# A change to a kernel

A Trainium2 kernel in Tile. Each change is traced through the code before it is run; then its result is given, and at the end why.

## The inputs

From the reference program:

~~~python
D_MODEL = 2048
BATCH = 1
SEQ = 256
DEPTH = 1
D_MIX = D_MODEL
ATTN_WIDTH = D_MIX // 2
SSM_WIDTH = D_MIX - ATTN_WIDTH
DIFF_HEAD_DIM = 64
N_DIFF_HEADS = ATTN_WIDTH // (2 * DIFF_HEAD_DIM)
SSM_GROUP = 16
N_SSM_GROUPS = SSM_WIDTH // SSM_GROUP
SSM_STATE = 64
D_FF = ((8 * D_MODEL) // 3 + 255) // 256 * 256
Q_BLOCK = 128
DT_MIN = 1e-3
DT_MAX = 1e-1
LN_EPS = 1e-5
RMS_EPS = 1e-5
DEEPNORM_ALPHA = (2 * DEPTH) ** 0.25
DEEPNORM_BETA = (8 * DEPTH) ** -0.25
FFN_RES_WEIGHT = 0.5
N_SUBLAYERS = 3
IN_COLS = 3 * ATTN_WIDTH + SSM_WIDTH
kernel_name = 'hymba_style_diffattn_s5_macaron_deepnorm_adaln'
~~~

The reference program's inputs, by name, type and shape:

~~~text
x: float32 [1, 256, 2048]
c: float32 [1, 2048]
w_cond: float32 [1, 2048, 18432]
b_cond: float32 [1, 18432]
ffn1_w1: float32 [1, 2048, 5632]
ffn1_w3: float32 [1, 2048, 5632]
ffn1_w2: float32 [1, 5632, 2048]
w_in: float32 [1, 2048, 4096]
lambda_q1: float32 [1, 64]
lambda_k1: float32 [1, 64]
lambda_q2: float32 [1, 64]
lambda_k2: float32 [1, 64]
subln_g: float32 [1, 128]
ssm_a_re: float32 [1, 64, 64]
ssm_a_im: float32 [1, 64, 64]
ssm_log_dt: float32 [1, 64]
ssm_b_re: float32 [1, 64, 64, 16]
ssm_b_im: float32 [1, 64, 64, 16]
ssm_c_re: float32 [1, 64, 16, 64]
ssm_c_im: float32 [1, 64, 16, 64]
ssm_d: float32 [1, 1024]
glu_w: float32 [1, 1024, 1024]
glu_b: float32 [1, 1024]
w_out: float32 [1, 2048, 2048]
ffn2_w1: float32 [1, 2048, 5632]
ffn2_w3: float32 [1, 2048, 5632]
ffn2_w2: float32 [1, 5632, 2048]
ln_g: float32 [1, 3, 2048]
ln_b: float32 [1, 3, 2048]
~~~

## The kernel

This version passes the check below. Parts that the changes do not touch are left out, as marked.

~~~python
import math
from contextlib import ExitStack
import numpy as np
import concourse.bass as bass
import concourse.tile as tile
from concourse import mybir
from concourse.masks import make_identity
F32 = mybir.dt.float32
F32R = mybir.dt.float32r
I32 = mybir.dt.int32
AF = mybir.ActivationFunctionType
ALU = mybir.AluOpType
AX = mybir.AxisListType
D = 2048
T = 256
F = 5632
NK = D // 128
NF = F // 128
ALPHA = 2.0 ** 0.25
EPS = 1e-5
LAMBDA_INIT = 0.8 - 0.6 * math.exp(0.0)
PIECES = ((0, 16), (16, 16), (32, 12))
NH = 8
NG = 32
# ... lines 25 to 41 stand in the diff
    def __init__(self, engine):
        self.engine, self.ops = engine, []
    def __getattr__(self, name):
        def call(out, *a, **k):
            n = 1
            for d in out.shape[1:]:
                n *= d
            self.ops.append((0.07 + n / 960.0, lambda: getattr(self.engine, name)(out, *a, **k)))
        return call
    def take(self):
        ops, self.ops = self.ops, []
        return ops
class Job:
    def __init__(self, mm, src, post=None, hold=False):
        self.mm, self.src, self.hold = mm, src, hold
        self.pre, self.post = [], [post] if post else []
def tile_layer(tc, A, out):
    nc = tc.nc
    V, S, PE, SP, GP = nc.vector, nc.scalar, nc.tensor, nc.sync, nc.gpsimd
    with ExitStack() as ctx:
        sb = ctx.enter_context(tc.tile_pool(name="sb", bufs=1))
        ring = ctx.enter_context(tc.tile_pool(name="ring", bufs=2))
        gvp = ctx.enter_context(tc.tile_pool(name="gvp", bufs=2))
        tmp = ctx.enter_context(tc.tile_pool(name="tmp", bufs=2))
        dram = ctx.enter_context(tc.tile_pool(name="dram", bufs=1, space=bass.MemoryType.DRAM))
        psp = ctx.enter_context(tc.tile_pool(name="psp", bufs=8, space=bass.MemoryType.PSUM))
        ctx.enter_context(tc.manual_schedule())
        def psum():
            return psp.tile([128, 512], F32, tag="ps", name="ps")
        def slab(name, dt=F32):
            return sb.tile([128, D], dt, tag="slab", name=name, bufs=NSLAB)
        def small(shape, name, bufs=2, dt=F32, tag=None):
            return tmp.tile(shape, dt, tag=tag or name, name=name, bufs=bufs)
        def w1(shape, name):
            return small(shape, name, 5, tag="w1")
        def w2(shape, name):
            return small(shape, name, 3, tag="w2")
        def cells(t):
            n = [0]
            def take(name=None, w=NG, dt=F32):
                n[0] += 1
                v = t[:, (n[0] - 1) * NG:(n[0] - 1) * NG + w]
                return v.bitcast(dt) if dt != F32 else v
            return take
        ident = sb.tile([128, 128], F32, tag="ident", name="ident")
        make_identity(nc, ident)
        ones = sb.tile([128, 128], F32, tag="ones", name="ones")
        V.memset(ones, 1.0)
        mask = sb.tile([128, 384], F32, tag="mask", name="mask")
        GP.memset(mask, 0.0)
        for c0 in (0, 256):
            GP.affine_select(out=mask[:, c0:c0 + 128], in_=mask[:, c0:c0 + 128], compare_op=ALU.is_ge, fill=NEG,
                             base=0, pattern=[[-1, 128]], channel_multiplier=1)
        shapes = dict(cT=(NK,), bcT=(9, NK), lngT=(3, NK), lnbT=(3, NK), s5a=(3, NG), s5d=(8,), glub=(8,), sublng=(1,))
        sizes = {k: int(np.prod(v)) for k, v in shapes.items()}
        cst = sb.tile([128, sum(sizes.values())], F32, tag="cst", name="cst")
        SP.dma_start(cst, A["cst"])
# ... lines 99 to 103 left out
        cT, bcT, lngT, lnbT, s5a, s5d, glub, sublng = (view[k] for k in shapes)
        lamv = w1([128, 4, 64], "lamv")
        SP.dma_start(lamv, A["lamv"].rearrange("(o a) b -> o a b", o=1).to_broadcast([128, 4, 64]))
# ... lines 107 to 109 left out
        growD = dram.tile([3, D], F32, tag="growD", name="growD")
        scrA = dram.tile([8, 128, 1536], F32, tag="scrA", name="scrA")
        scrB = dram.tile([8, 128, D], F32, tag="scrB", name="scrB")
# ... lines 113 to 115 left out
        st = {"gv_rate": 0.0, "s5_rate": 0.0, "gv_credit": 0.0, "s5_credit": 0.0}
        gv_order = [(u, kt) for u in UNITS for kt in range(NK)]
# ... lines 118 to 121 left out
        def gv_load(k):
            while gv_n["load"] < min(k, len(gv_order)):
                n = gv_n["load"]
                (kind, blk, i), kt = gv_order[n]
                t = gvp.tile([128, 1024], F32, tag="gv", name="gv", bufs=GVB)
                rows = A["w_cond"][kt * 128:(kt + 1) * 128]
                if kind == "p":
                    SP.dma_start(t.rearrange("p (b x) -> p b x", b=2), rows[:, blk * D:(blk + 2) * D]
                                 .rearrange("p (b q x) -> p b q x", b=2, q=4)[:, :, i, :])
                else:
                    SP.dma_start(t, rows[:, blk * D + i * 1024:blk * D + (i + 1) * 1024])
# ... lines 133 to 147 left out
                gv_end(u, st.pop("acc"))
        def gv_end(u, a):
            kind, blk, i = u
            if kind == "p":
                ks = slice(4 * i, 4 * i + 4)
                P = {}
                def total():
                    P["p"] = psum()
                    for j in range(8):
                        PE.matmul(P["p"][:, j:j + 1], a[:, j * 128:(j + 1) * 128], ones[:, 0:1], start=True, stop=True)
                def finish():
                    p, gs, bt = P.pop("p"), GS[blk][:, ks], BT[blk][:, ks]
                    V.scalar_tensor_tensor(out=gs, in0=p[:, 4:8], scalar=1.0, in1=bcT[:, blk + 1, ks],
                                           op0=ALU.add, op1=ALU.add)
                    if blk == 0:
                        V.tensor_tensor(bt, p[:, 0:4], bcT[:, blk, ks], op=ALU.add)
                    else:
                        sub = blk // 3 - 1
                        V.tensor_tensor(bt, lnbT[:, sub, ks], gs, op=ALU.mult)
                        V.tensor_tensor(bt, bt, bcT[:, blk, ks], op=ALU.add)
                        V.tensor_tensor(bt, bt, p[:, 0:4], op=ALU.add)
                        V.tensor_tensor(gs, gs, lngT[:, sub, ks], op=ALU.mult)
# ... lines 170 to 195 stand in the diff
                put(kx(st["U"][0], k), kx(st["U"][1], k), x[:, (k % 4) * T:(k % 4 + 1) * T],
                    GS[blk][:, k:k + 1], BT[blk][:, k:k + 1], k % 2)
        def gv_until(*key):
            while key not in st:
                if not any(stream.due.values()):
                    gv_step()
                stream.flush()
        def drain():
            st["gv_credit"] += st["gv_rate"]
            while st["gv_credit"] >= 1.0:
                st["gv_credit"] -= 1.0
                if gv_n["done"] < len(gv_order):
                    gv_step()
            st["s5_credit"] = min(st["s5_credit"], st["s5_rate"]) + st["s5_rate"]
            while bg5 and st["s5_credit"] > 0.0:
                cost, f = bg5.pop(0)
                f()
                st["s5_credit"] -= cost
        def drain_s5():
            while bg5:
                bg5.pop(0)[1]()
        phase = ExitStack()
        ctx.enter_context(phase)
        def open_phase(name):
            phase.close()
            st["ph"] = phase.enter_context(tc.tile_pool(name=name, bufs=2))
        def pslab(name):
            return st["ph"].tile([128, D], F32, tag="pslab", name=name)
        def vexp(V, o, x, take, n=NG):
            xc, k, r, p, q = (take(w=n) for _ in range(5))
# ... lines 226 to 238 left out
        def vsincos(V, so, co, x, take):
            k, r, z, a, b, s, c, e = (take() for _ in range(8))
            V.tensor_scalar(k, x, 2.0 / math.pi, MAGIC, op0=ALU.mult, op1=ALU.add)
# ... lines 242 to 255 left out
            V.tensor_scalar(e, e, MAGIC, None, op0=ALU.subtract)
            V.scalar_tensor_tensor(k, in0=e, scalar=-4.0, in1=k, op0=ALU.mult, op1=ALU.add)
            V.tensor_scalar(a, k, 0.0, None, op0=ALU.is_equal)
            V.tensor_tensor(e, k, k, op=ALU.mult)
            V.tensor_scalar(b, e, 4.0, None, op0=ALU.is_equal)
            V.tensor_tensor(a, a, b, op=ALU.subtract)
            V.tensor_scalar(e, e, 1.0, None, op0=ALU.is_equal)
            V.tensor_tensor(b, k, e, op=ALU.mult)
            V.tensor_tensor(so, s, a, op=ALU.mult)
            V.tensor_tensor(e, c, b, op=ALU.mult)
            V.tensor_tensor(so, so, e, op=ALU.add)
            V.tensor_tensor(co, c, a, op=ALU.mult)
            V.tensor_tensor(e, s, b, op=ALU.mult)
            V.tensor_tensor(co, co, e, op=ALU.subtract)
        def cmul(V, ore, oim, ar, ai, br, bi, t1, t2, conj_im=False):
            V.tensor_tensor(t1, ar, br, op=ALU.mult)
            V.tensor_tensor(t2, ai, bi, op=ALU.mult)
            V.tensor_tensor(ore, t1, t2, op=ALU.add if conj_im else ALU.subtract)
            V.tensor_tensor(t1, ar, bi, op=ALU.mult)
            V.tensor_tensor(t2, ai, br, op=ALU.mult)
            if conj_im:
                V.tensor_tensor(oim, t2, t1, op=ALU.subtract)
            else:
# ... lines 279 to 285 stand in the diff
            vexp(E, dt, ldt, p2)
            E.tensor_tensor(u, are, dt, op=ALU.mult)
            vexp(E, mag, u, p2)
            E.tensor_tensor(u, aim, dt, op=ALU.mult)
            vsincos(E, sn, cs, u, p2)
            E.tensor_tensor(lr, mag, cs, op=ALU.mult)
            E.tensor_tensor(li, mag, sn, op=ALU.mult)
            E.tensor_scalar(kr, lr, -1.0, None, op0=ALU.add)
            E.tensor_tensor(u, kr, are, op=ALU.mult)
            E.tensor_tensor(v, li, aim, op=ALU.mult)
            E.tensor_tensor(u, u, v, op=ALU.add)
            E.tensor_tensor(v, kr, aim, op=ALU.mult)
            E.tensor_tensor(ki, li, are, op=ALU.mult)
            E.tensor_tensor(ki, ki, v, op=ALU.subtract)
            E.tensor_tensor(v, are, are, op=ALU.mult)
            E.tensor_tensor(kr, aim, aim, op=ALU.mult)
            E.tensor_tensor(v, v, kr, op=ALU.add)
            E.reciprocal(v, v)
            E.tensor_tensor(kr, u, v, op=ALU.mult)
            E.tensor_tensor(ki, ki, v, op=ALU.mult)
            E.tensor_tensor(u, mag, mag, op=ALU.mult)
            E.tensor_tensor(r4, u, u, op=ALU.mult)
            cmul(E, q3, q4, cs, sn, cs, sn, q1, q2)
# ... lines 309 to 312 left out
            def begin():
                W["a"], W["b"], W["f"] = slab("s5w"), slab("s5w"), [pslab("s5f"), pslab("s5f")]
                W["X"] = [W["b"][:, 0:1024]] * 2
                W["est"] = W["b"][:, 1024:2048]
                GP.memset(W["b"][:, 0:1024], 0.0)
                for x in W["f"]:
                    GP.memset(x[:, 0:1280], 0.0)
                GP.dma_start(scrA[:, :, 1024:1536].rearrange("b p x -> p b x"),
                             W["b"][:, 0:512].unsqueeze(1).to_broadcast([128, 8, 512]))
                W["dI"] = W["f"][0][:, 1280:1536].rearrange("p (b x) -> p b x", b=8)
                for g in range(4):
                    sl = slice(32 * g, 32 * g + 32)
                    V.tensor_tensor(W["dI"][sl], ident[sl, sl].unsqueeze(1).to_broadcast([32, 8, 32]),
                                    s5d[sl].unsqueeze(2).to_broadcast([32, 8, 32]), op=ALU.mult)
            def v3(x, i):
                return x[:, i * 128:(i + 1) * 128].rearrange("p (g h) -> p g h", h=16)
            def quarter(q):
                def load():
                    GP.dma_start(W["f"][1][:, 1280:1792].rearrange("p (k x) -> p k x", k=4),
                                 A["s5bc"][:, :, q * 128:(q + 1) * 128])
                return load
            def quarter_ops(q):
# ... lines 335 to 341 stand in the diff
                    lrb, lib = wide(lr, g0, 8, 16), wide(li, g0, 8, 16)
                    cmul(E, w[0][3], w[1][3], wide(kr, g0, 8, 16), wide(ki, g0, 8, 16), B[0], B[1], t[0], t[1])
                    E.tensor_scalar(t[2], B[3], -1.0, None, op0=ALU.mult)
                    for i in range(4):
                        if i < 3:
                            cmul(E, w[0][2 - i], w[1][2 - i], w[0][3 - i], w[1][3 - i], lrb, lib, t[0], t[1])
                        src = (B[2], t[2]) if i == 0 else (c[0][i - 1], c[1][i - 1])
                        cmul(E, c[0][i], c[1][i], src[0], src[1], lrb, lib, t[0], t[1], True)
                    bg5[0:0] = E.take()
                return go
            def pads(b):
                def go():
                    X = W["X"][b % 2].rearrange("p (r g j e h) -> p r g j e h", r=2, g=4, j=4, e=2)
                    Fv = W["f"][b % 2][:, 0:1280].rearrange("p (r g k e h) -> p r g k e h", r=2, g=4, k=5, e=2)
                    gs = slice(4 * (b % 2), 4 * (b % 2) + 4)
                    for e in range(2):
                        ps_ = slice(e * 64, e * 64 + 64)
                        for r in range(2):
                            src = W["a"][ps_, r * 512:(r + 1) * 512].rearrange("p (j g h) -> p g j h", j=4, h=16)
                            S.copy(X[ps_, r, :, :, e, :], src[:, gs])
                            src = W["a"][ps_, 1024 + r * 512:1024 + (r + 1) * 512].rearrange("p (j g h) -> p g j h",
                                                                                            j=4, h=16)
                            S.copy(Fv[ps_, r, :, 1:5, e, :], src[:, gs])
                            S.copy(Fv[ps_, r, :, 0, e, :], W["c0"][r][ps_, gs, :])
                return go
            def mats(b):
                def go():
                    X, Fb, est = W["X"][b % 2], W["f"][b % 2], W["est"]
                    for r in range(2):
                        p = psum()
                        for g in range(4):
                            PE.transpose(p[:, g * 128:(g + 1) * 128], X[:, (r * 4 + g) * 128:(r * 4 + g + 1) * 128],
                                         ident)
                        S.copy(est[:, r * 512:(r + 1) * 512], p)
                    GP.dma_start(scrA[b, :, 0:1024], est)
                    GP.dma_start(scrB[b, :, 0:1280], Fb[:, 0:1280])
                    pk = psum()
                    for g in range(4):
                        for r in range(2):
                            PE.matmul(pk[32 * g:32 * g + 32, 0:128],
# ... lines 382 to 386 left out
                    GP.tensor_tensor(ks[:, 0:32], ks[:, 0:32], W["dI"][:, b, :], op=ALU.add)
                    GP.dma_start(KD[b], ks)
                    for j in range(4):
                        n = 128 - 32 * j
                        GP.dma_start(
# ... lines 392 to 394 left out
            def tables(hf):
                g0 = 16 * hf
                def go():
                    if hf == 0:
                        for k in ("a", "b", "f", "X", "est", "dI", "c0"):
                            W.pop(k)
                        W["cs"], W["rt"] = slab("tabc"), slab("tabr")
                    x = W["cs"].rearrange("p (r g c) -> p r g c", r=2, c=64)
                    R3 = W["rt"][:, 0:1024].rearrange("p (g c) -> p g c", c=64)
# ... lines 404 to 409 left out
                    for n in (1, 2, 4, 8, 16, 32):
                        t = [W["rt"][:, 1024 + i * 512:1024 + i * 512 + 16 * n].rearrange("p (g c) -> p g c", c=n)
# ... lines 412 to 418 left out
                    def store():
                        d = scrB[4 * hf:4 * hf + 4, :, 1280:2048].rearrange("b p (r x) -> p b r x", r=3)
                        for r in range(3):
                            src = W["cs"][:, r * 1024:(r + 1) * 1024] if r < 2 else W["rt"][:, 0:1024]
                            GP.dma_start(d[:, :, r, :], src.rearrange("p (b x) -> p b x", b=4))
                        if hf == 1:
                            W.clear()
# ... lines 426 to 438 left out
        def lam_prep():
# ... lines 440 to 443 left out
            vexp(V, ex, sm, cells(w1([128, 256], "lamc")), 2)
            V.tensor_tensor(lam, ex[:, 0:1], ex[:, 1:2], op=ALU.subtract)
            V.tensor_scalar(lam, lam, LAMBDA_INIT, None, op0=ALU.add)
        class Stream:
            def __init__(self):
                self.jobs, self.q, self.raws, self.parts = [], [], {}, {}
# ... lines 450 to 452 left out
            def later(self, n, f):
                self.due.setdefault(self.done + n, []).append(f)
            def add(self, jobs):
                self.q += jobs
            def load_to(self, k):
                while self.ld < min(k, len(self.q), self.limit):
                    t = ring.tile([128, CH], F32, tag="raw", name="raw", bufs=RAW)
                    src = self.q[self.ld].src
                    SP.dma_start(t if len(src.shape) == 2 else t.rearrange("p (a b) -> p a b", a=src.shape[1]), src)
                    self.raws[self.ld] = t
                    self.ld += 1
            def split_to(self, k):
                while self.sp < min(k, len(self.q), self.limit):
                    self.load_to(self.sp + 1)
                    raw = self.raws.pop(self.sp)
                    hi = ring.tile([128, CH], F32R, tag="hi", name="hi", bufs=AHEAD)
                    lo = ring.tile([128, CH], F32R, tag="lo", name="lo", bufs=AHEAD)
# ... lines 470 to 474 left out
            def run(self, n):
                for _ in range(n):
# ... lines 477 to 480 left out
                    for f in j.post:
# ... lines 482 to 492 left out
        stream = Stream()
        def pairs(name):
            return [slab(name + "h", F32R) for _ in range(2)], [slab(name + "l", F32R) for _ in range(2)]
        def kx(tiles, k, t0=0, t1=T):
# ... lines 497 to 505 left out
        def form_a(p, hi, lo, UH, UL, k0, first, last):
            for k in range(8):
                w = hi[:, k * 128:(k + 1) * 128]
                PE.matmul(p, w, kx(UH, k0 + k), start=first and k == 0, stop=False)
                PE.matmul(p, w, kx(UL, k0 + k), start=False, stop=False)
            for k in range(8):
                PE.matmul(p, lo[:, k * 128:(k + 1) * 128], kx(UH, k0 + k), start=False, stop=last and k == 7)
        def form_b1(p, hi, lo, AH, AL, k0, t, first, last):
            ts = slice(t * 128, t * 128 + 128)
            for i in range(2):
                w = hi[:, i * 512:(i + 1) * 512]
                PE.matmul(p, kx(AH, k0 + i, ts.start, ts.stop), w, start=first and i == 0, stop=False)
                PE.matmul(p, kx(AL, k0 + i, ts.start, ts.stop), w, start=False, stop=False)
            for i in range(2):
                PE.matmul(p, kx(AH, k0 + i, ts.start, ts.stop), lo[:, i * 512:(i + 1) * 512],
# ... lines 521 to 524 left out
        def last_block(B, ops, db, sub):
            held = []
            def mk(k0, first, last, src):
                def mm(hi, lo):
                    if first:
                        B["pd"] = [psum(), psum()]
                    form_b1(B["pd"][0], hi, lo, *ops(), k0, 0, first, last)
                    held.append((hi, lo, k0))
# ... lines 533 to 535 left out
                    ln_token(sub, 0)
# ... lines 537 to 540 left out
                    ln_token(sub, 1)
# ... lines 542 to 553 left out
        def residual(t, db, p):
            cs = slice(db * 512, (db + 1) * 512)
            Y = st["Y"][t]
            r = w2([128, 512], "r")
            V.tensor_tensor(r, p, st["G"][:, cs], op=ALU.mult)
            V.tensor_tensor(Y[:, cs], r, Y[:, cs], op=ALU.add)
            V.bn_stats(st["st"][t][:, db, :], Y[:, cs])
        def ln_token(sub, t):
# ... lines 562 to 567 left out
            if sub == 2:
                gb, bb = st["gb"]
                for q in range(2):
                    cs = slice(q * 1024, (q + 1) * 1024)
                    V.scalar_tensor_tensor(out=Y[:, cs], in0=Y[:, cs], scalar=mv[:, 0:1], in1=gb[:, cs],
                                           op0=ALU.subtract, op1=ALU.mult)
                    V.scalar_tensor_tensor(out=Y[:, cs], in0=Y[:, cs], scalar=rs, in1=bb[:, cs],
                                           op0=ALU.mult, op1=ALU.add)
                    SP.dma_start(out[t * 128:(t + 1) * 128, cs], Y[:, cs])
                return
            for q in range(4):
                cs = slice(q * 512, (q + 1) * 512)
                V.tensor_scalar(Y[:, cs], Y[:, cs], mv[:, 0:1], rs, op0=ALU.subtract, op1=ALU.mult)
        def load_affine(sub):
            st["gb"] = slab("gb"), slab("bb")
            for x, n in zip(st["gb"], ("lng", "lnb")):
                SP.dma_start(x, A[n][sub:sub + 1, :].to_broadcast([128, D]))
        def turn(k2):
            p = psum()
            for i in range(2):
                for t in range(2):
                    PE.transpose(p[:, i * 256 + t * 128:i * 256 + (t + 1) * 128],
                                 st["Y"][t][:, (2 * k2 + i) * 128:(2 * k2 + i + 1) * 128], ident)
            return p
        def affine(t, q, last):
            def go():
                gb, bb = st["gb"]
                cs = slice(q * 1024, (q + 1) * 1024)
                Y = st["X"][t][:, cs]
                V.tensor_tensor(Y, Y, gb[:, cs], op=ALU.mult)
                def add():
                    V.tensor_tensor(Y, Y, bb[:, cs], op=ALU.add)
                    if last:
                        st.pop("gb")
                stream.later(1, add)
# ... lines 603 to 605 left out
        def ffn(w13, w2, blk):
            jobs = []
            B = {}
            def mk_ko(q, f):
# ... lines 610 to 612 left out
                def mm(hi, lo):
                    if first:
                        B["ko", f] = psum()
                    for m in range(2):
                        p = B["ko", f][:, m * 256:(m + 1) * 256]
                        for k in range(4):
                            w = hi[:, m * 512 + k * 128:m * 512 + (k + 1) * 128]
                            PE.matmul(p, w, kx(st["U"][0], 4 * q + k), start=first and k == 0 and m == 0, stop=False,
                                      skip_group_check=True)
                            PE.matmul(p, w, kx(st["U"][1], 4 * q + k), start=False, stop=False, skip_group_check=True)
                    for m in range(2):
                        p = B["ko", f][:, m * 256:(m + 1) * 256]
                        for k in range(4):
                            PE.matmul(p, lo[:, m * 512 + k * 128:m * 512 + (k + 1) * 128], kx(st["U"][0], 4 * q + k),
                                      start=False, stop=last and k == 3, skip_group_check=True)
                def post():
# ... lines 629 to 641 left out
                    if q == 3:
                        stream.later(1, lambda: up_post(a, f))
# ... lines 644 to 646 left out
                return Job(mm, w13[f, :, :, q * 512:(q + 1) * 512].rearrange("m p x -> p m x"), post)
            def up_post(p, slot):
# ... lines 649 to 653 left out
                def mul():
                    V.tensor_tensor(h, s, p[:, 256:512], op=ALU.mult)
                    stream.later(1, hi)
                def hi():
                    S.copy(hh, h)
                    stream.later(1, lo)
                def lo():
                    V.tensor_tensor(hl, h, hh.bitcast(F32), op=ALU.subtract)
                stream.later(1, mul)
            def mk_up(ft, m, h, slot):
                def mm(hi, lo):
                    if m == 0 and h == 0:
                        B["ps"] = psum()
                    form_a(B["ps"][:, m * 256:(m + 1) * 256], hi, lo, *st["U"], 8 * h, h == 0, h == 1)
                def post():
                    up_post(B["ps"], slot)
                return Job(mm, halves(w13[ft, m], h), post if m and h else None)
            def mk_down(pi, db, c, nch, f):
                def mm(hi, lo):
                    if c == 0:
                        B["pd"] = [psum(), psum()]
                    form_b(B["pd"], hi, lo, *st["H"], c * 2, c == 0, c == nch - 1)
                def post():
                    cs = slice(db * 512, (db + 1) * 512)
                    if pi == 0 and db == 0:
                        st["Y"] = [slab("Y"), slab("Y")]
                    for t in range(2):
                        p, y = B["pd"][t], st["Y"][t][:, cs]
                        if pi == 0:
                            S.copy(y, p)
                        elif pi == 1:
# ... lines 685 to 687 left out
                src = halves(w2[db, f // 4], f // 2 % 2)
                if pi == 2 and db == 3:
                    B["n"] = nch
                    if c >= nch - 4:
                        return tail(c * 2, c == 0, c == nch - 1, src)
                return Job(mm, src, post if c == nch - 1 else None)
            def load_gate():
                gv_until("ready", blk + 2)
                st["G"] = pslab("G")
                GP.dma_start(st["G"], growD[blk // 3:blk // 3 + 1, :].to_broadcast([128, D]))
            def z(t):
                def go():
                    Y, X = st["Y"][t], st["X"][t]
                    V.tensor_tensor(Y, Y, st["G"], op=ALU.mult)
                    stream.later(1, lambda: V.scalar_tensor_tensor(out=Y, in0=X, scalar=ALPHA, in1=Y,
                                                                   op0=ALU.mult, op1=ALU.add))
                    if t == 1:
                        st.pop("X")
                return go
            tail = last_block(B, lambda: st["H"], 3, blk // 3)
            for q in range(4):
                for f in range(16):
                    jobs.append(mk_ko(q, f))
                jobs[16 * q].pre.append(lambda q=q: gv_until("ready", blk, q))
            for pi, (f0, nf) in enumerate(PIECES):
                for s in range(16 if pi == 0 else 0, nf):
# ... lines 714 to 726 stand in the diff
            M = {}
            def chain(*fs):
                def go(i=0):
                    fs[i]()
                    if i + 1 < len(fs):
                        stream.later(1, lambda: go(i + 1))
                return go
            def mk_s(t, hf):
                def mm(hi, lo):
                    if hf == 0 and t % 2 == 0:
                        M["ps", t // 2] = psum()
                    M["pt"] = p = M["ps", t // 2][:, (t % 2) * T:(t % 2 + 1) * T]
                    for k in range(8):
                        w = hi[:, k * 128:(k + 1) * 128]
                        PE.matmul(p, w, kx(st["U"][0], 8 * hf + k), start=hf == 0 and k == 0 and t % 2 == 0,
                                  stop=False, skip_group_check=True)
                        PE.matmul(p, w, kx(st["U"][1], 8 * hf + k), start=False, stop=False, skip_group_check=True)
                    for k in range(8):
                        PE.matmul(p, lo[:, k * 128:(k + 1) * 128], kx(st["U"][0], 8 * hf + k), start=False,
                                  stop=hf == 1 and k == 7, skip_group_check=True)
                def post():
                    s = w1([128, 4, 64], "sT")
# ... lines 749 to 751 left out
                    GP.dma_start(sD[t * 128:(t + 1) * 128], s)
                    if t % 4 == 3:
# ... lines 754 to 756 left out
                        for i in range(4):
                            GP.dma_start(
# ... lines 759 to 761 left out
                return Job(mm, halves(A["win_a"][t], hf), post if hf else None)
            def mk_qk(h, which, hf):
                def mm(hi, lo):
                    if hf == 0:
                        M["ps"] = psum()
                    form_a(M["ps"][:, 0:256], hi, lo, *st["U"], 8 * hf, hf == 0, hf == 1)
                def post():
# ... lines 769 to 771 left out
                return Job(mm, halves(A["win_a"][8 + 2 * h + (which == "k")], hf), post if hf else None)
            def mk_v(db, c):
                def mm(hi, lo):
                    if c == 0:
                        M["pd"] = [psum(), psum()]
                    form_b(M["pd"], hi, lo, *st["U"], c * 2, c == 0, c == 7)
                def post():
# ... lines 779 to 782 left out
                return Job(mm, halves(A["win_v"][db, c // 2], c % 2), post if c == 7 else None)
            def s5_load(b):
                def go():
                    e, m = slab("s5e"), st["ph"].tile([128, D], F32, tag="s5m", name="s5m")
                    GP.dma_start(e[:, 0:1536], scrA[b])
                    GP.dma_start(m, scrB[b])
                    M["b", b] = (e, m)
                return go
            def s5_batch(b):
                X = {}
                def enter():
                    X["e"], X["m"] = e, m = M.pop(("b", b))
                    X["p"] = p = psum()
                    for r in range(2):
                        for g in range(4):
                            PE.matmul(p[:, r * 256 + g * 64:r * 256 + (g + 1) * 64],
                                      e[:, r * 512 + g * 128:r * 512 + (g + 1) * 128],
                                      M["U4"][:, (4 * b + g) * 64:(4 * b + g + 1) * 64], start=True, stop=True)
                def rot():
# ... lines 802 to 804 left out
                    X["a"], X["c"] = a, c = w2([128, 2, 256], "sa"), w2([128, 2, 256], "sb")
# ... lines 806 to 815 left out
                def back():
                    a, c, d = X.pop("a"), X.pop("c"), w2([128, 2, 256], "sd")
# ... lines 818 to 820 left out
                    GP.memset(h[:, :, :, 0:1], 0.0)
# ... lines 822 to 825 left out
                def leave():
                    e, m, h = X["e"], X["m"], X["h"]
                    p = psum()
                    for g in range(4):
                        o = p[:, g * 64:(g + 1) * 64]
                        PE.matmul(o, e[:, 1024 + g * 128:1024 + (g + 1) * 128],
                                  M["U4"][:, (4 * b + g) * 64:(4 * b + g + 1) * 64], start=True, stop=False)
                        for r in range(2):
                            PE.matmul(o, m[:, r * 640 + g * 160 + 32:r * 640 + (g + 1) * 160],
# ... lines 835 to 837 left out
                    for i in range(4):
                        GP.dma_start(yD[b * 128:(b + 1) * 128, i, :].rearrange("(g p) c -> p g c", p=32),
# ... lines 840 to 846 left out
            def load_y():
                M["g"] = st["ph"].tile([128, D], F32, tag="s5m", name="g")
                M["yt"] = st["ph"].tile([128, D], F32, tag="s5m", name="yt")
                for t in range(8):
                    GP.dma_start(M["yt"][:, t * T:(t + 1) * T], yD[t * 128:(t + 1) * 128].rearrange("p i c -> p (i c)"))
# ... lines 852 to 863 left out
            def g_lo(i):
                def go():
                    cs = slice(i * 1024, (i + 1) * 1024)
                    V.tensor_tensor(M["gl"][0][:, cs], M["g"][:, cs], M["gh"][0][:, cs].bitcast(F32), op=ALU.subtract)
                return go
            def head(h):
                X = {}
                parts = (slice(0, 128), slice(128, 384))
                def scores():
                    q, k = M["q"], M["k"]
                    X["p"] = []
                    for c in range(2):
                        p = psum()
                        rows = slice(64 * c, 64 * c + 64)
                        PE.matmul(p[:, 0:128], q[rows, h * T:h * T + 128], k[rows, h * T:h * T + 128],
                                  start=True, stop=True)
                        PE.matmul(p[:, 128:384], q[rows, h * T + 128:h * T + 256], k[rows, h * T:(h + 1) * T],
                                  start=True, stop=True)
                        X["p"].append(p)
                def top():
                    X["pr"] = pr = st["ph"].tile([128, 2, 384], F32, tag="pr", name="pr")
# ... lines 885 to 891 left out
                def exps():
                    pr, nb = X["pr"], X["nb"]
                    X["sm"] = sm = small([128, 2, 2], "sm")
                    for c in range(2):
                        for t, cs in enumerate(parts):
                            S.activation(pr[:, c, cs], pr[:, c, cs], AF.Exp, scale=0.125, bias=nb[:, c, t:t + 1],
                                         accum_out=sm[:, c, t:t + 1])
                def norm():
                    pr = X["pr"]
                    X["ri"], nl = ri, _ = small([128, 2, 2], "ri"), small([128, 2], "nl")
                    nl = _
                    V.reciprocal(ri, X["sm"])
                    V.tensor_scalar(nl, ri[:, 1, :], lam, -1.0, op0=ALU.mult, op1=ALU.mult)
                    for t, cs in enumerate(parts):
                        S.mul(pr[:, 1, cs], pr[:, 1, cs], nl[:, t:t + 1])
                def diff():
                    pr, ri = X["pr"], X["ri"]
                    for t, cs in enumerate(parts):
                        V.scalar_tensor_tensor(out=pr[:, 0, cs], in0=pr[:, 0, cs], scalar=ri[:, 0, t:t + 1],
                                               in1=pr[:, 1, cs], op0=ALU.mult, op1=ALU.add)
                def w_turn():
                    pr = X["pr"]
                    p = psum()
                    for i in range(3):
                        PE.transpose(p[:, i * 128:(i + 1) * 128], pr[:, 0, i * 128:(i + 1) * 128], ident)
                    S.copy(M["q"][:, h * T:(h + 1) * T], p[:, 0:256])
                    S.copy(M["k"][:, h * T:h * T + 128], p[:, 256:384])
                def av():
                    w = [M["q"][:, h * T:h * T + 128], M["q"][:, h * T + 128:(h + 1) * T], M["k"][:, h * T:h * T + 128]]
                    v = [M["v"][:, t * 1024 + h * 128:t * 1024 + (h + 1) * 128] for t in range(2)]
                    p = psum()
                    PE.matmul(p[:, 0:128], w[0], v[0], start=True, stop=True)
                    PE.matmul(p[:, 128:256], w[1], v[0], start=True, stop=False)
                    PE.matmul(p[:, 128:256], w[2], v[1], start=False, stop=True)
# ... lines 926 to 947 left out
            def o_turn(h0, h1):
                def go():
                    for h2 in range(h0, h1, 2):
                        p = psum()
                        for i in range(4):
                            h, t = h2 + i // 2, i % 2
                            PE.transpose(p[:, i * 128:(i + 1) * 128],
                                         M["v"][:, t * 1024 + h * 128:t * 1024 + (h + 1) * 128], ident)
# ... lines 956 to 960 left out
            def mk_glu(j):
                def mm(hi, lo):
                    M["ps"] = psum()
                    form_a(M["ps"][:, 0:256], hi, lo, M["gh"], M["gl"], 0, True, True)
                def post():
                    s, h = w1([128, T], "sg"), w1([128, T], "h")
                    if j == 0:
                        M["AH"], M["AL"] = pairs("A")
# ... lines 969 to 975 left out
                    stream.later(1, mul)
                    stream.later(2, lambda: V.tensor_tensor(hl, h, hh.bitcast(F32), op=ALU.subtract))
                return Job(mm, halves(A["gluw"][j // 2], j % 2), post)
# ... lines 979 to 981 left out
            def mk_o(db, i):
                c = order[i]
                def mm(hi, lo):
                    if i == 0:
                        M["pd"] = [psum(), psum()]
                    form_b(M["pd"], hi, lo, M["AH"], M["AL"], c * 2, i == 0, i == 7)
                def post():
                    for t in range(2):
                        residual(t, db, M["pd"][t])
                src = halves(A["wout"][db, c // 2], c % 2)
                if db == 3 and i >= 4:
                    return tail(c * 2, False, i == 7, src)
                return Job(mm, src, post if i == 7 else None)
            def load_gate():
                gv_until("ready", 5)
                st["G"] = slab("G")
                GP.dma_start(st["G"], growD[1:2, :].to_broadcast([128, D]))
# ... lines 999 to 1005 left out
            jobs += [mk_s(t, hf) for hf in range(2) for t in range(8)]
            jobs += [mk_v(db, c) for db in range(2) for c in range(8)]
            for h in range(NH):
                jobs += [mk_qk(h, w, hf) for w in "qk" for hf in range(2)]
            jobs += [mk_glu(j) for j in range(8)]
            jobs += [mk_o(db, c) for db in range(4) for c in range(8)]
            for b in range(8):
                if b < 2:
                    jobs[8 + b].pre.append(s5_load(b))
                jobs[S5_AT + S5_STEP * b].pre.append(s5_batch(b))
            e = S5_AT + S5_STEP * 7 + 5
            jobs[e].post.append(load_y)
            jobs[e + 3].post.append(chain(gelu(range(4)), gelu(range(4, 8)), g_hi, g_lo(0), g_lo(1)))
            for h in range(NH):
                jobs[36 + 4 * h].pre.append(head(h))
            jobs[64].post.append(start_U)
            jobs[65].post.append(chain(o_norm(0, 4), o_turn(0, 4), o_norm(4, 6), o_turn(4, 6)))
            jobs[71].post.append(chain(o_norm(6, 8), o_turn(6, 8)))
            jobs[68].post.append(load_gate)
            return jobs
# ... lines 1026 to 1028 left out
        parts = [ffn(A["f1w13"], A["f1w2"], 0), mixer(), ffn(A["f2w13"], A["f2w2"], 6)]
# ... lines 1030 to 1033 left out
        def load_xT(q):
            st["xT", 0, q] = x = xT[q // 2][:, (q % 2) * 1024:(q % 2 + 1) * 1024]
            SP.dma_start(x.rearrange("p (k t) -> p k t", t=T), A["xT"][:, 4 * q:4 * q + 4, :])
        def steps(n):
            for _ in range(n):
                if gv_n["done"] % NK == 8 and gv_n["done"] < 64:
                    load_xT(gv_n["done"] // NK)
                gv_step()
        def affines():
            for i, (q, t) in enumerate((q, t) for q in range(2) for t in range(2)):
                stream.later(2 * i + 2, affine(t, q, i == 3))
        stream.limit = 0
        steps(NK)
        stream.limit = 10 ** 6
        stream.load_to(RAW)
        stream.flush()
        steps(2)
        stream.split_to(AHEAD)
        for i in range(64):
            n = 18 + (i + 1) * 14 // 12 if i < 12 else 32 + i - 11
            n = min(n, 64)
            stream.q[i].post.append(lambda n=n: steps(n - gv_n["done"]))
        stream.run(48)
        xT.clear()
        stream.run(16)
        bg5.extend(fill)
        bg5.extend(rest)
        new_stats()
        def load_x():
# ... lines 1063 to 1071 stand in the diff
        open_phase("ph1")
        st["X"] = st["Y"]
        load_affine(0)
        st["U"] = pairs("U")
        def modulated(k2):
            p = turn(k2)
            for k in (2 * k2, 2 * k2 + 1):
                put(kx(st["U"][0], k), kx(st["U"][1], k), p[:, (k % 2) * T:(k % 2 + 1) * T],
                    GS[3][:, k:k + 1], BT[3][:, k:k + 1], k % 2)
        for k2 in range(4):
            modulated(k2)
        for i in range(2):
            stream.later(i, lambda i=i: [modulated(4 + 2 * i + j) for j in range(2)])
        stream.later(2, affines)
        new_stats()
        st["gv_rate"] = R_MX[0]
        stream.run(64)
        st["gv_rate"] = R_MX[1]
        stream.run(40)
        stream.flush()
        gv_until("ready", 6, 0)
        open_phase("ph2")
# ... lines 1094 to 1105 left out
                    modulate(6, q)
        for k2 in range(2):
            kept(k2)
        for i in range(3):
            stream.later(i, lambda i=i: [kept(2 + 2 * i + j) for j in range(2)])
        stream.later(3, affines)
        new_stats()
        st["gv_rate"] = R_F2[0]
        stream.run(48)
        xT.clear()
        stream.run(16)
        st["gv_rate"] = R_F2[1]
        stream.run(len(parts[2]) - 64 - 24)
        load_affine(2)
        stream.run(24)
        stream.flush()
def layout(inp):
    a = {k: np.asarray(v) for k, v in inp.items()}
    o = {}
    x = a["x"][0]
    o["x"] = x
    o["xT"] = x.T.reshape(NK, 128, T).transpose(1, 0, 2)
    o["cT"] = a["c"][0].reshape(NK, 128).T
    o["w_cond"] = a["w_cond"][0]
    o["bcT"] = a["b_cond"][0].reshape(9, NK, 128).transpose(2, 0, 1)
    o["bg"] = a["b_cond"][0].reshape(9, D)[2::3]
    o["lng"], o["lnb"] = a["ln_g"][0], a["ln_b"][0]
    o["lngT"] = a["ln_g"][0].reshape(3, NK, 128).transpose(2, 0, 1)
    o["lnbT"] = a["ln_b"][0].reshape(3, NK, 128).transpose(2, 0, 1)
    for i in (1, 2):
        up = [a[f"ffn{i}_w{j}"][0].reshape(NK, 128, NF, 128).transpose(2, 1, 0, 3) for j in (1, 3)]
        o[f"f{i}w13"] = np.stack(up, 1).reshape(NF, 2, 128, D)
        o[f"f{i}w2"] = (a[f"ffn{i}_w2"][0].reshape(NF // 4, 4, 128, 4, 512).transpose(3, 0, 2, 1, 4)
                        .reshape(4, NF // 4, 128, D))
    def cols(w):
        return w.reshape(-1, 128, w.shape[1] // 128, 128).transpose(2, 1, 0, 3)
    def blocks(w):
        return (w.reshape(-1, 4, 128, w.shape[1] // 512, 512).transpose(3, 0, 2, 1, 4)
                .reshape(w.shape[1] // 512, -1, 128, D))
    w = a["w_in"][0]
    q, k, s = (cols(w[:, i:i + 1024]) for i in (0, 1024, 3072))
    o["win_a"] = np.concatenate([s, np.stack([q, k], 1).reshape(16, 128, NK, 128)]).reshape(24, 128, D)
    o["win_v"] = blocks(w[:, 2048:3072])
    o["gluw"] = cols(a["glu_w"][0]).reshape(4, 2, 128, 1024).transpose(0, 2, 1, 3).reshape(4, 128, D)
    o["wout"] = blocks(a["w_out"][0])
    o["glub"] = a["glu_b"][0].reshape(8, 128).T
    o["sublng"] = a["subln_g"][0].reshape(128, 1)
    o["lamv"] = np.stack([a[f"lambda_{n}"][0] for n in ("q1", "k1", "q2", "k2")])
    def states(v):
        return v.reshape((32, 2, 64) + v.shape[2:]).swapaxes(0, 1).swapaxes(1, 2).reshape((128, 32) + v.shape[2:])
    o["s5a"] = np.stack([states(a["ssm_a_re"][0]), states(a["ssm_a_im"][0]),
                         states(np.repeat(a["ssm_log_dt"][0][:, None], 64, 1))], 1)
    o["s5bc"] = np.stack([states(v) for v in (a["ssm_b_re"][0], a["ssm_b_im"][0],
                                              a["ssm_c_re"][0].swapaxes(1, 2), a["ssm_c_im"][0].swapaxes(1, 2))],
                         1).reshape(128, 4, 512)
    o["s5d"] = a["ssm_d"][0].reshape(8, 128).T
    o["cst"] = np.concatenate([o.pop(k).reshape(128, -1) for k in ("cT", "bcT", "lngT", "lnbT", "s5a", "s5d", "glub",
                                                                   "sublng")], 1)
    return {k: np.ascontiguousarray(v) for k, v in o.items()}
def kernel(**inputs):
# ... lines 1166 to 1171 left out
    out = nc.dram_tensor("out_0_dram", (T, D), F32, kind="ExternalOutput").ap()
# ... lines 1173 to 1175 left out
    return r.results[0]["out_0_dram"].reshape(1, T, D)
~~~

## The check

Each version is built for the chip and then run in the instruction-level simulator with its race detector on. The run must end, and the outputs must be finite and agree with the reference within bounds. A version can fail by a data race, a semaphore race, a deadlock, NaN or inf, wrong values, a read of memory that it has not written, or a refusal by the build. The simulator fills memory that was never written with NaN and refuses most reads of bytes that still belong to an earlier tile. Tile gives a tile its slot at its first write; tiles of one tag take their slots in the order in which the code first writes them, while other ready work may be reordered; a deadlock over slots is found when the kernel is built. The race detector takes semaphore waits and drains, with what follows from them, as order. Queue order serves between TensorE's matmuls and transposes, except in the row-tile case below; on another engine it does not order a compute instruction's write after an earlier compute instruction's read, whatever the distance. It also counts as data races, when nothing orders them, two engines on one PSUM bank and 32-partition quadrant, reads included; two matmuls from different row tiles of one tiling mode into one bank and quadrant; and two Pool instructions in which different Q7 cores both read or both write the same 16 partitions, the cores being counted from each operand's start partition. A wait on an engine's compute instruction covers its earlier compute instructions. Most reads of SBUF or PSUM bytes last written under another tensor's name are refused, padding included.

## Change 1, to the kernel above

~~~diff
--- before.py
+++ after.py
@@ -25,17 +25,19 @@
 NSLAB = 12
 GVB = 4
 CH = 1024
+DL = 2
 RAW = 4
 AHEAD = 4
 KOP = (0, 4, 8, 12)
-UNITS = ([("p", 0, q) for q in range(4)] + [("p", 3, q) for q in range(4)] + [("g", 2, h) for h in range(2)]
+UNITS = ([("p", 0, q) for q in range(4)] + [("g", 2, h) for h in range(2)] + [("p", 3, q) for q in range(4)]
          + [("g", 5, h) for h in range(2)] + [("p", 6, q) for q in range(4)] + [("g", 8, h) for h in range(2)])
-R_F1 = (0.5, 0.75, 0.6)
+R_F1 = (0.5, 0.8, 0.5)
 R_MX = (0.6, 0.3)
 R_F2 = (0.9, 0.6)
 S5_AT = 20
 S5_STEP = 4
-LOAD_X = 190
+LOAD_X = 222
+Z_AT = (226, 231)
 MAGIC = 12582912.0
 NEG = -1.0e30
 class Later:
@@ -170,26 +172,29 @@
                     st["ready", blk, i] = True
                     if ("xT", blk, i) in st:
                         modulate(blk, i)
-                stream.later(1, total)
-                stream.later(2, finish)
+                stream.later(DL, total)
+                stream.later(DL + 1, finish)
                 return
             sub = blk // 3
+            brow = [w2([1, 512], "brow") for _ in range(2)]
+            def load_row():
+                for j in range(2):
+                    SP.dma_start(brow[j], A["bg"][sub:sub + 1, i * 1024 + j * 512:i * 1024 + (j + 1) * 512])
             def gate(q):
                 def go():
                     p = psum()
                     cs = slice(q * 512, (q + 1) * 512)
                     PE.matmul(p, ones, a[:, (q % 2) * 512:(q % 2 + 1) * 512], start=True, stop=False)
-                    brow = w2([1, 512], "brow")
-                    SP.dma_start(brow, A["bg"][sub:sub + 1, cs])
-                    PE.matmul(p, ones[0:1, :], brow, start=False, stop=True)
+                    PE.matmul(p, ones[0:1, :], brow[q % 2], start=False, stop=True)
                     g = w2([128, 512], "grow")
                     V.tensor_scalar(g, p, 1.0, 1.0 if sub == 1 else 0.5, op0=ALU.add, op1=ALU.mult)
                     GP.dma_start(growD[sub:sub + 1, cs], g[0:1, :])
                     if q == 3:
                         st["ready", blk] = True
                 return go
-            stream.later(1, gate(2 * i))
-            stream.later(2, gate(2 * i + 1))
+            load_row()
+            stream.later(DL, gate(2 * i))
+            stream.later(DL + 1, gate(2 * i + 1))
         def modulate(blk, q):
             x = st.pop(("xT", blk, q))
             for k in range(4 * q, 4 * q + 4):
@@ -279,7 +284,8 @@
                 V.tensor_tensor(oim, t1, t2, op=ALU.add)
         def s5_prep():
             E = Later(V)
-            p2 = cells(st["ph"].tile([128, 38 * NG], F32, tag="cells", name="cells", bufs=1))
+            pool = st["ph"].tile([128, 38 * NG], F32, tag="cells", name="cells", bufs=1)
+            p2 = cells(pool)
             are, aim, ldt = s5a[:, 0, :], s5a[:, 1, :], s5a[:, 2, :]
             dt, mag, cs, sn, lr, li, kr, ki, u, v, r4, c4, s4, q1, q2, q3, q4 = (p2() for _ in range(17))
             W = {}
@@ -335,7 +341,7 @@
                 g0 = 8 * q
                 def go():
                     B = [v3(W["f"][1][:, 1280:1792], i) for i in range(4)]
-                    t = [v3(W["f"][0][:, 1536:1920], i) for i in range(3)]
+                    t = [v3(pool[:, 17 * NG:17 * NG + 384], i) for i in range(3)]
                     w = [[v3(W["a"], 4 * r + j) for j in range(4)] for r in range(2)]
                     c = [[v3(W["a"], 8 + 4 * r + j) for j in range(4)] for r in range(2)]
                     W["c0"] = (B[2], t[2])
@@ -714,13 +720,12 @@
                     for m in range(2):
                         for h in range(2):
                             jobs.append(mk_up(f0 + s, m, h, s))
-                    if pi == 2 and s == 0:
-                        jobs[-1].post.append(load_gate)
-                    if pi == 2 and s in (4, 6):
-                        jobs[-1].post.append(z(s // 2 - 2))
                 for db in range(4):
                     for c in range(nf // 2):
                         jobs.append(mk_down(pi, db, c, nf // 2, f0 + 2 * c))
+            jobs[LOAD_X].post.append(load_gate)
+            for t in range(2):
+                jobs[Z_AT[t]].post.append(z(t))
             return jobs
         def mixer():
             jobs = []
@@ -1063,9 +1068,9 @@
             st["X"] = [slab("X"), slab("X")]
             for t in range(2):
                 SP.dma_start(st["X"][t], A["x"][t * 128:(t + 1) * 128, :])
-        stream.q[LOAD_X].post.append(load_x)
+        stream.q[LOAD_X].post.insert(0, load_x)
         st["gv_rate"], st["s5_rate"] = R_F1[:2]
-        stream.q[LOAD_X].post.append(lambda: (drain_s5(), st.update(gv_rate=R_F1[2])))
+        stream.q[LOAD_X].post.insert(0, lambda: (drain_s5(), st.update(gv_rate=R_F1[2])))
         stream.run(len(parts[0]) - 64)
         stream.flush()
         gv_until("ready", 3, 3)
~~~

### Trace

1. The hunks, in order.
- Constants: `DL = 2` is new. `g,2` moves ahead of `p,3` in `UNITS`. `R_F1` becomes (0.5, 0.8, 0.5), `LOAD_X` 222, `Z_AT` (226, 231).
- `gv_end`: total/finish and the gates move to `DL` and `DL+1`. The two `brow` tiles (tag `w2`, 3 slots) are loaded by SP at unit end, not in the gate.
- `s5_prep`: the cell tile gets the name `pool`.
- `quarter_ops`: the three 128-column temporaries move from `W["f"][0]` to `pool[:, 544:928]`.
- `ffn`: `load_gate` goes to job 222, `z(0)` and `z(1)` to 226 and 231.
- Main: `load_x` and `drain_s5` are inserted at the front of job 222's post list.

2. Job numbers of an FFN. There are 64 `mk_ko` jobs, 32 down jobs (64 to 95), 64 up (96 to 159), 32 down (160 to 191), 48 up (192 to 239) and 24 down (240 to 263). Job 222 lies in the last up group. Z at 226 and 231 issues its second operation one job later, by 232. The last down group starts at 240, so Y holds pi 1's sum and is complete before more is added. That order holds.

3. Post order at 222. `load_gate` is appended when the FFN is made. Then `insert(0, load_x)` and `insert(0, drain...)` give drain, `load_x`, `load_gate`. The S5 work ends and `W.clear()` lets go of its slabs before `slab("X")` asks for two. `z(0)` at 226 reads `st["X"]`, set at 222. In FFN 2 the same index runs `load_gate` alone, and `gv_until` steps until `("ready", 8)`.

4. Could `gv_until("ready", 2)` at 222 find its unit missing? `done` is 64 at job 43 and stays there until 64. From then on the rate is 0.5: `g,2` finishes at 80 and 96, at jobs 95 and 127. It is ready long before 222. `p,3` ends at 160, at drain 192, job 255; its finish is due three jobs on, before 264. `modulate` is not involved there. This closes.

5. Startup with `DL` = 2. Unit `p,0,1` ends at n = 32, job 11, and its finish is due near 14; `pre` of job 16 needs it. `p,0,2` ends at job 27 for job 32, `p,0,3` at 43 for 48. If one were late, `gv_until` flushes. The accumulator's slot count is in left-out lines and is not judged.

6. The temporaries in `pool`. Seventeen cells of 32 columns end at 544; 544 + 384 = 928, within 38*32 = 1216. Every slice of `t` is written by `cmul` or `tensor_scalar` before it is read. The cells from 17 up are scratch of `vexp` and `vsincos`, run earlier through the `bg5` list. `W["c0"]` keeps `t[2]` until `pads` copies it. Both uses carry one tile's name, so the tracker orders them. Lines 309 to 312 are unseen.

7. Operand legality of `brow`. SP writes `[1, 512]` from one row of `bg`, and the matmul takes `ones[0:1, :]` and `brow[q % 2]`, both from partition 0, K = 1, N = 512 fp32, one bank. With q = 2i and 2i+1, indices 0 and 1 match columns `i*1024 + j*512`. Values agree with the old form.

8. Lifetime of `brow`. Previously a `brow` was filled and read inside one gate, so it held a `w2` slot for no other code. Now both are first written at unit end, and their readers stand two and three jobs later. Two of three `w2` slots are held meanwhile. Who else asks for `w2` in that window? Inside `ffn` the name `w2` is the weight argument, so FFN posts are out. `residual` takes one `r`, written and read on the spot; the third slot serves. `grow` likewise fits, since gate 2i has just read `brow[0]`.

9. `s5_batch` is different: `rot` takes `a, c = w2(...), w2(...)`, both live until `back`, which takes a third, `d`. With two `brow` tiles held only one slot is left.

10. Do they coincide? At FFN 1's end `done` is 64 + 200*0.5 = 164 with credit 0, if drain runs once a job. `g,5,0` completes at 176, so 12 steps at rate 0.6. In floating point the fifth credit is 0.9999999999999999, under 1, so steps lag by one and the twelfth falls at drain 21, job 20. Its gates are then due near 22 and 23. `jobs[S5_AT]` is job 20, where `s5_batch(0)` enters in `pre`. The batch must be over in about five jobs (`load_y` is posted at S5_AT + 28 + 5), so `rot` is due about job 21. The exact delays are left out.

11. The order then is: SP writes `brow[0]` and `brow[1]` after job 20 (slots 0, 1), `rot` writes `a` (slot 2), and `c` needs a slot. None is released: `a` is read by later rotation work, and both `brow` readers are gate matmuls written after `rot`. Under `manual_schedule()` each engine keeps the code's order, and the first write of `c` waits for a release by PE that is written later in the code. If `rot` were due with the first gate but listed ahead of it, the result is the same. If listed behind it, `brow[0]` is free, and `a` and `c` could fit. Could PE reach the gate meanwhile, since its next splits were made four jobs ahead? Possibly in queue terms, but then `grow` also needs the slot of `brow[1]`, and slots are resolved as the build goes.

12. The second half, `g,5,1`, ends at 192: 28 steps, drain 47, job 46. Batch 6 entered at 44 and may still hold `sa` and `sb`; batch 7 enters at 48 with the gates due near 48 and 49. That is a second possible meeting.

13. Weighing. Z order, the slab turnover and the temporaries close. No unordered access appears, since Tile tracks each named tile. The fault that stands out is `w2`: two long-lived `brow` tiles against `rot`'s pair in three slots, around mixer job 21. It rests on unseen delays in `s5_batch` and `run`, so it is likely and not certain. The forecast is a slot deadlock found at the build. If it passes, this is the riskiest access, closed only by the gate being listed ahead of `rot`.

Verdict before the run: it deadlocks (chance of passing: 37 in 100).

### Result

The version deadlocked.

~~~text
DeadlockException: Deadlock detected!
Tile brow_9932 (needed by I-9934, InstDMACopy from kernel.py::182) is waiting for a slot of tag 'w2' of pool 'tmp' (bufs=3); all of that tag's slots are held by brow_9931, sa_9896, sb_9897.
If the tiles on a line above must be live at the same time, raise bufs= for their tag or give some of them another tag.
  line 1178, in kernel: with tile.TileContext(nc) as tc:
~~~

## Trying a fix

Steps 8 to 11 found it, with the order turned round: `sa_9896` and `sb_9897` came first, `brow_9931` took the third `w2` slot, and the row copy at line 182 (I-9934) cannot place `brow_9932`. The bias already lies in `bcT`, so no row tile is needed.

~~~diff
--- before.py
+++ after.py
@@ -177,14 +177,14 @@
                 return
             sub = blk // 3
-            brow = [w2([1, 512], "brow") for _ in range(2)]
-            def load_row():
-                for j in range(2):
-                    SP.dma_start(brow[j], A["bg"][sub:sub + 1, i * 1024 + j * 512:i * 1024 + (j + 1) * 512])
+            def add_bias():
+                for j in range(8):
+                    aj, k = a[:, j * 128:(j + 1) * 128], 8 * i + j
+                    V.scalar_tensor_tensor(out=aj, in0=ident, scalar=bcT[:, blk, k:k + 1], in1=aj,
+                                           op0=ALU.mult, op1=ALU.add)
             def gate(q):
                 def go():
                     p = psum()
                     cs = slice(q * 512, (q + 1) * 512)
-                    PE.matmul(p, ones, a[:, (q % 2) * 512:(q % 2 + 1) * 512], start=True, stop=False)
-                    PE.matmul(p, ones[0:1, :], brow[q % 2], start=False, stop=True)
+                    PE.matmul(p, ones, a[:, (q % 2) * 512:(q % 2 + 1) * 512], start=True, stop=True)
                     g = w2([128, 512], "grow")
                     V.tensor_scalar(g, p, 1.0, 1.0 if sub == 1 else 0.5, op0=ALU.add, op1=ALU.mult)
@@ -193,5 +193,5 @@
                         st["ready", blk] = True
                 return go
-            load_row()
+            add_bias()
             stream.later(DL, gate(2 * i))
             stream.later(DL + 1, gate(2 * i + 1))
@@ -1134,5 +1134,4 @@
     o["w_cond"] = a["w_cond"][0]
     o["bcT"] = a["b_cond"][0].reshape(9, NK, 128).transpose(2, 0, 1)
-    o["bg"] = a["b_cond"][0].reshape(9, D)[2::3]
     o["lng"], o["lnb"] = a["ln_g"][0], a["ln_b"][0]
     o["lngT"] = a["ln_g"][0].reshape(3, NK, 128).transpose(2, 0, 1)
~~~

`ident` times column `bcT[:, blk, 8 * i + j]` adds one bias value to each accumulator column, and the `ones` matmul sums it in. No tile outlives its gate in `w2`, so `sa`, `sb` and `sd` fit again; `grow` needs one slot briefly, as before. No space is added. Risks: left-out lines may use `bg` or treat the accumulator specially, and the slab or PSUM order around jobs 222 to 231 may hide a second deadlock. Chance of passing: 77 in 100.

The patched version passed the check.

The pass confirms that the build no longer stops over `w2` and that the values hold with the bias folded into the accumulator; the patched version was not run on a chip. The patch cures the fault. It gives up the early row load together with `brow` and the input `bg`, and adds eight Vector operations per gate unit. The `DL` delays, the new job numbers and the moved temporaries stay; no run tested those hunks alone.

## Why change 1 failed

The deciding rule is in the message and the check's slot rule: tiles of one tag are first written in the code's order, and a first write that finds no free slot must not stand ahead of the code that frees one, if that code in turn has to wait for that write or for work behind it. In `s5_batch`, `back` pops the pair that `rot` took and asks for a third tile, `sd`, so even one `brow` that is still unread at that point would leave `sd` without a slot, if both tiles of the pair are still live when `sd` is first written; the lines that would show this are left out.

Before the change one `brow` was written and read inside its own gate, and `grow` could then reuse the freed slot, so 2 + 1 fitted.

On a chip. The build stops while the instructions are being ordered, so no program exists and nothing reaches a chip.

The trace in hindsight. Steps 8 to 11 decided it. Step 11 is false in its order: "SP writes `brow[0]` and `brow[1]` after job 20 (slots 0, 1)", with `c` waiting. By the message the `rot` pair was placed first and the second `brow` waited. Step 13 has the same slip: a pass "closed only by the gate being listed ahead of `rot`"; that order does not help when `rot` has run before the unit ends.

The job numbers in step 10 rest on left-out `run` and `s5_batch` lines. The message names no job, so the choice between the meetings of steps 10 and 12 stays open. Step 12's, where a batch already holds `sa` and `sb` when the unit ends, has the message's order; step 10's, with the unit ending at job 20 and `rot` due about job 21, has it only if those job numbers shift. The patched version has neither meeting, as it has no `brow`.

To carry over. When a load is moved ahead of its delayed reader, count every tile of its tag that is live across the new interval, with the units that can end between another helper's allocation and its release, against `bufs`.
